# A change to a kernel

A Trainium2 kernel in raw Bass. Each change is traced through the code before it is run; then its result is given, and at the end why.

## The inputs

From the reference program:

~~~python
D_MODEL = 2048
BATCH = 1
SEQ = 256
DEPTH = 2
N_A = DEPTH // 2
N_B = DEPTH - N_A
CHUNK = 128
D_A = D_MODEL
G_A = 16
GD_A = D_A // G_A
N_HEADS = 16
HEAD_DIM = 128
D_B = N_HEADS * HEAD_DIM
BLOCK_Q = 128
D_FF = 5632
CONV_W = 3
EPS = 1e-6
kernel_name = "yoco_gmlp_stickbreaking_hybrid"
_drawn_inputs = setup_inputs
def setup_inputs(seed: int = 0) -> dict:
    key = jax.random.key(seed)
    ks = jax.random.split(key, 24)
    f32 = jnp.float32
    def nrm(k, shape, scale):
        return jax.random.normal(k, shape, f32) * scale
    def gain(k, shape):
        return 1.0 + 0.02 * jax.random.normal(k, shape, f32)
    return {
        "x": jax.random.normal(ks[0], (BATCH, SEQ, D_MODEL), f32),
        "pre_mix_g": gain(ks[1], (DEPTH, D_MODEL)),
        "post_mix_g": gain(ks[2], (DEPTH, D_MODEL)),
        "pre_ffn_g": gain(ks[3], (DEPTH, D_MODEL)),
        "post_ffn_g": gain(ks[4], (DEPTH, D_MODEL)),
        "a_w_in": nrm(ks[5], (N_A, D_MODEL, 2 * D_A), D_MODEL ** -0.5),
        "a_v_norm_g": gain(ks[6], (N_A, D_A)),
        "a_w_spatial": nrm(ks[7], (N_A, G_A, CHUNK, CHUNK), CHUNK ** -0.5),
        "a_b_spatial": gain(ks[8], (N_A, G_A, CHUNK)),
        "a_w_out": nrm(ks[9], (N_A, D_A, D_MODEL), D_A ** -0.5),
        "kv_norm_g": gain(ks[10], (D_MODEL,)),
        "w_k": nrm(ks[11], (D_MODEL, D_B), D_MODEL ** -0.5),
        "w_v": nrm(ks[12], (D_MODEL, D_B), D_MODEL ** -0.5),
        "b_w_q": nrm(ks[13], (N_B, D_MODEL, D_B), D_MODEL ** -0.5),
        "b_w_o": nrm(ks[14], (N_B, D_B, D_MODEL), D_B ** -0.5),
        "ffn_w_up": nrm(ks[15], (DEPTH, D_MODEL, 2 * D_FF), D_MODEL ** -0.5),
        "ffn_conv_w": nrm(ks[16], (DEPTH, CONV_W, 2 * D_FF), CONV_W ** -0.5),
        "ffn_conv_b": nrm(ks[17], (DEPTH, 2 * D_FF), 0.02),
        "ffn_w_down": nrm(ks[18], (DEPTH, D_FF, D_MODEL), D_FF ** -0.5),
    }
def setup_inputs(seed=0):
    import zlib
    import numpy as np
    out = dict(_drawn_inputs(seed))
    spreads = {}
    factors = {'post_ffn_g': 3.572, 'a_v_norm_g': 16.501, 'a_b_spatial': 11.111, 'kv_norm_g': 86.701}
    for name, (base, spread) in spreads.items():
        noise = np.random.default_rng([zlib.crc32(name.encode()), seed]).standard_normal(out[name].shape)
        drawn = base * np.exp(spread * noise) if base else spread * noise
        out[name] = __import__('jax').numpy.asarray(drawn.astype(out[name].dtype))
    for name, factor in factors.items():
        out[name] = (out[name] * factor).astype(out[name].dtype)
    return out
~~~

## The kernel

This version passes the check below. Parts that the changes do not touch are left out, as marked.

~~~python
from contextlib import ExitStack
import concourse.bass as bass
from concourse import mybir
ALU = mybir.AluOpType
ACT = mybir.ActivationFunctionType
AX = mybir.AxisListType
F32 = mybir.dt.float32
F32R = mybir.dt.float32r
P = 128
BLK = 512
UK = 2
RING = 4
EPS = 1e-6
HI, LO = 0, 1
# ... lines 15 to 17 left out
        self.w, self.starts, self.step, self.pairs = w, starts, step, pairs
        self.units = w.shape[0] // (UK * P)
        self.first = before.end if before else 0
        self.block0 = before.block_end if before else 0
        self.end = self.first + 2 * pairs * self.units
        self.block_end = self.block0 + 2 * pairs
# ... lines 24 to 27 left out
def build_trunk(nc, x, pre_mix_g, post_mix_g, pre_ffn_g, post_ffn_g, a_w_in, a_v_norm_g, a_w_spatial,
                a_b_spatial, a_w_out, kv_norm_g, w_k, w_v, b_w_q, b_w_o, ffn_w_up, ffn_conv_w,
                ffn_conv_b, ffn_w_down, out):
    _, T, D = x.shape
    NH = T // P
    KT = D // P
    G = a_w_spatial.shape[1]
    FF = ffn_w_down.shape[1]
    FT = FF // P
    HEADS = w_k.shape[1] // P
    NB = D // BLK
    TB = BLK // P
    FP = FF // BLK
    TAPS = ffn_conv_w.shape[1]
    PAD = TAPS - 1
    ATT = T + P
    STEPS = HEADS // 2
    LAST = NB - 1
    SCALE = float(P) ** -0.5
    assert T == 2 * P and G == KT and HEADS == KT and a_w_spatial.shape[2] == P
    gate_v = Phase(None, a_w_in[0], (D, D + BLK), 2 * BLK, NB // 2)
    gate_u = Phase(gate_v, a_w_in[0], (0, BLK), 2 * BLK, NB // 2)
    a_out = Phase(gate_u, a_w_out[0], (0, BLK), 2 * BLK, NB // 2)
    up0 = Phase(a_out, ffn_w_up[0], (0, FF), BLK, FP)
    down0 = Phase(up0, ffn_w_down[0], (0, BLK), 2 * BLK, NB // 2)
    q_in = Phase(down0, b_w_q[0], (0, BLK), 2 * BLK, NB // 2)
    k_in = Phase(q_in, w_k, (0, BLK), 2 * BLK, NB // 2)
    v_in = Phase(k_in, w_v, (0, BLK), 2 * BLK, NB // 2)
    b_out = Phase(v_in, b_w_o[0], (0, BLK), 2 * BLK, NB // 2)
# ... lines 57 to 59 left out
    UP, DOWN = (up0, up1), (down0, down1)
    NORMED = (a_out, down0, b_out, down1)
# ... lines 62 to 67 left out
    def place(name, shape, dtype, start):
        return nc.alloc_sbuf_tensor_at(name, [shape[0], *shape[1:]], dtype, offset=start)
    def sb(name, shape, dtype=F32):
# ... lines 71 to 73 left out
        return place(name, shape, dtype, region(size))
    KB = 1024
    h = sb("h", [P, NH, D])
    raw = sb("raw", [P, RING, UK, BLK])
    w_hi = sb("w_hi", [P, RING, UK, BLK], F32R)
    w_lo = sb("w_lo", [P, RING, UK, BLK], F32R)
    x_at = region(32 * KB)
    x_parts = place("x_parts", [P, KT, 2, T], F32R, x_at)
    post_gain = place("post_gain", [P, D], F32, x_at)
    mixed = place("mixed", [P, NB, NH, BLK], F32, x_at + 16 * KB)
    att = place("att", [P, HEADS, ATT], F32, x_at)
    log_beta = place("log_beta", [P, 2, ATT], F32, x_at + 24 * KB)
    att_exp = place("att_exp", [P, 2, ATT], F32, x_at + 27 * KB)
    arena = region(FT * 2 * T * 4)
    u_t = place("u_t", [P, KT, T], F32, arena)
    v_nat = place("v_nat", [P, NH, G, P], F32, arena + 16 * KB)
    mix_parts = place("mix_parts", [P, KT, 2, T], F32R, arena + 32 * KB)
    ws_t = place("ws_t", [P, G, P], F32, arena + 64 * KB)
# ... lines 92 to 99 left out
    g_parts = place("g_parts", [P, FT, 2, T], F32R, arena)
    val = place("val", [P, NH, D], F32, arena)
    q_t = place("q_t", [P, HEADS, T], F32, arena + 16 * KB)
    k_t = place("k_t", [P, HEADS, T], F32, arena + 32 * KB)
    kv_parts = place("kv_parts", [P, KT, 2, T], F32R, arena + 48 * KB)
    kv_raw = place("kv_raw", [P, KT, 2, T], F32, arena + 48 * KB)
    o_parts = place("o_parts", [P, KT, 2, T], F32R, arena + 16 * KB)
# ... lines 107 to 120 left out
    diag = place("diag", [P, NH, P], F32, conv_at)
    junk = place("junk", [P, NH, BLK], F32, silu_at)
    ident = sb("ident", [P, P])
    ones_r = sb("ones_r", [P, P], F32R)
    later = sb("later", [P, P], F32R)
    ones = sb("ones", [P, P])
    row_scale = sb("row_scale", [P, T])
    mask = sb("mask", [P, P])
    NGAIN = 5 * KT
    gains = sb("gains", [P, NGAIN])
# ... lines 131 to 142 left out
    PRE_GAIN = (0, 2 * KT, KT, 3 * KT)
    KV_GAIN = 4 * KT
    KV_NORM = 2
    with ExitStack() as ctx:
        ps = ctx.enter_context(nc.psum_tensor("ps", [P, 8, BLK], F32))
        def sem(name):
            return ctx.enter_context(nc.semaphore(name))
        x_loaded = [sem(f"x_loaded{c}") for c in range(NB)]
# ... lines 151 to 169 left out
        unit_hi = sem("unit_hi")
        unit_split = sem("unit_split")
        unit_used = sem("unit_used")
        evacuated = sem("evacuated")
# ... lines 174 to 180 left out
        group_ready = sem("group_ready")
# ... lines 182 to 185 left out
        h_new = [sem(f"h_new{half}") for half in range(NH)]
# ... lines 187 to 189 left out
        diag_ready = sem("diag_ready")
        row_spread = sem("row_spread")
        row_ready = sem("row_ready")
        combined = sem("combined")
        x_turned = sem("x_turned")
        x_hi_ready = sem("x_hi_ready")
        x_ready = sem("x_ready")
        kv_kept = sem("kv_kept")
# ... lines 198 to 203 left out
        g_ready = sem("g_ready")
# ... lines 205 to 210 left out
        summed = sem("summed")
        weighted = sem("weighted")
        o_hi_ready = sem("o_hi_ready")
# ... lines 214 to 227 stand in the diff
        WEIGHTED = [28, 28, 29, 29, 31, 31, 34, 34]
        OUT_SLOT = [32, 32, 33, 33, 35, 35, 38, 38]
        def weighted_bank(j):
            return 4 + j % 4
        def kv_tiles(b):
            return range(KT * (b - 1) // (NB - 1), KT * b // (NB - 1))
# ... lines 234 to 238 left out
        def _(sp):
            def load_stream(c):
                sp.dma_start(h[:, :, c * BLK:(c + 1) * BLK], x[0, :, c * BLK:(c + 1) * BLK].rearrange(
                    "(a p) d -> p a d", p=P)).then_inc(x_loaded[c], 16)
            def load_pair(ph, i, fresh=False):
                for hb in range(2):
                    for u in range(ph.units):
# ... lines 246 to 248 left out
                        if not (fresh and k < RING):
                            sp.wait_ge(unit_split, i * (2 * ph.units) + (ph.first + k - RING + 1))
# ... lines 251 to 265 left out
        def _(pool):
# ... lines 267 to 311 left out
            for s, ph in enumerate(NORMED):
                if s == 2:
                    for j in range(STEPS):
                        pool.wait_ge(weights_ready, j + 1)
                        for c in (0, T):
                            heads = att[:, 2 * j:2 * j + 2, c:c + P]
                            last = pool.affine_select(out=heads, in_=heads, compare_op=ALU.is_gt, fill=0.0, base=0,
# ... lines 319 to 330 left out
        def _(act):
            def units(base, a, b):
                for k in range(a, b):
                    slot = k % RING
                    if isinstance(base, int):
                        act.wait_ge(raw_loaded[slot], 16 * ((base + k) // RING + 1))
                    else:
                        act.wait_ge(raw_loaded[slot], base_loads[0] + 16 * (k // RING + 1))
                    if not isinstance(base, int) or base + k >= RING:
                        act.wait_ge(unit_used, base + (k - RING + 1))
                    act.copy(w_hi[:, slot, :, :], raw[:, slot, :, :]).then_inc(unit_hi, 1)
            base_loads = [None]
            def copy_low(block_no, used, bank, scale=None):
                act.wait_ge(unit_used, used)
                act.wait_ge(evacuated, block_no)
                src = ps[:, bank:bank + TB, T:2 * T]
                ins = act.copy(low[:, :, :], src) if scale is None else act.mul(low[:, :, :], src, scale)
# ... lines 348 to 354 stand in the diff
                    if half == 0:
# ... lines 356 to 362 stand in the diff
                    for half in range(NH):
                        act.wait_ge(h_new[half], NB * (t - 1) + c + 1)
                    act.wait_ge(squared, NH * NB * t)
                else:
                    act.wait_ge(x_loaded[c], 16)
                if t + c:
                    act.wait_ge(pre_squared, NB * t + c)
                for half in range(NH):
                    last = act.activation(junk[:, half, :], h[:, half, c * BLK:(c + 1) * BLK], ACT.Square,
                                          accum_out=stream_sq[:, half, c:c + 1])
                last.then_inc(pre_squared, 1)
            def x_high(t, tiles):
                for k in tiles:
                    act.wait_ge(x_turned, KT * t + k + 1)
# ... lines 377 to 389 stand in the diff
                          ).then_inc(mix_gains_loaded, 16)
            act.preload_act_table_set("gelu_apprx_tanh_and_others")
            act.dma_start(gain_rows[2 * KT:4 * KT, :], pre_ffn_g.rearrange("l (k p) -> (l k) p", p=P)
# ... lines 393 to 407 stand in the diff
            x_high(0, range(2, TB))
            units(0, 1, 2)
            square_stream(0, 0)
            x_high(0, range(TB, 2 * TB))
            units(0, 2, 3)
            square_stream(0, 1)
            x_high(0, range(2 * TB, 3 * TB))
            units(0, 3, RING + 2)
            x_high(0, range(3 * TB, KT))
            square_stream(0, 2)
            square_stream(0, 3)
            units(0, RING + 2, gate_v.units)
# ... lines 420 to 429 stand in the diff
                act.wait_ge(combined, b + 1)
                tiles = u_t[:, b * TB:(b + 1) * TB, :]
                act.activation(tiles, tiles, ACT.Gelu_apprx_tanh).then_inc(u_ready, 1)
            U = gate_v.units
# ... lines 434 to 472 left out
            for b in range(1, NB):
                units(a_out.unit(b), 0, RING)
                square(0, b - 1)
                units(a_out.unit(b), RING, U)
# ... lines 477 to 483 stand in the diff
                act.wait_ge(conv_step, 3 * ff_block + 3)
                if not isinstance(j, int) or j:
                    act.wait_ge(gated, j)
                act.activation(silu[:, :, :], conv[:, :, :], ACT.Silu).then_inc(silu_ready, 1)
            def ffn_high(layer, i):
                act.wait_ge(gated, i + layer * FP + 1)
                act.copy(g_parts[:, bass.ds(i * TB, TB), HI, :], conv[:, :, :]).then_inc(g_hi_ready, 1)
# ... lines 491 to 526 left out
            for ph in (q_in, k_in):
                for b in range(NB):
# ... lines 529 to 531 left out
                    done, bank = ph.block0 + b - 1, column_bank((b + 1) % 2)
                    scaled = (ph is q_in) or b == 0
                    copy_low(done, ph.unit(b), bank, SCALE if scaled else None)
                    units(ph.unit(b), RING, RING + 2)
                    if ph is q_in:
                        kv_high(kv_tiles(b))
# ... lines 538 to 546 stand in the diff
                act.wait_ge(scored, j + 1)
                if j:
                    act.wait_ge(att_dve, 4 * (j - 1) + 3)
                act.activation(att_log[:, :, :], ps[:, 4:6, 0:ATT], ACT.Abs).then_inc(att_act, 1)
                act.wait_ge(att_act, 4 * j + 1)
                act.activation(att_log[:, :, :], att_log[:, :, :], ACT.Exp, scale=-1.0).then_inc(att_act, 1)
                act.wait_ge(att_act, 4 * j + 2)
                act.activation(att_log[:, :, :], att_log[:, :, :], ACT.Ln, bias=1.0).then_inc(att_act, 1)
            def att_split(j):
# ... lines 556 to 558 left out
                act.copy(sp_hi[:, :, :], att_sp[:, :, :]).then_inc(att_act, 1)
# ... lines 560 to 593 left out
        def _(dve):
            def units(base, a, b):
                for k in range(a, b):
                    slot = k % RING
                    dve.wait_ge(unit_hi, base + (k + 1))
                    dve.tensor_tensor(w_lo[:, slot, :, :], raw[:, slot, :, :], w_hi[:, slot, :, :].bitcast(F32),
                                      ALU.subtract).then_inc(unit_split, 1)
# ... lines 601 to 605 left out
            def add_low(to, low_no, bank, scale=None):
                dve.wait_ge(low_copied, low_no)
                src = ps[:, bank:bank + TB, 0:T]
                if scale is None:
                    dve.tensor_tensor(to, src, low[:, :, :], ALU.add).then_inc(evacuated, 1)
                else:
                    dve.scalar_tensor_tensor(out=to, in0=src, scalar=scale, in1=low[:, :, :],
                                             op0=ALU.mult, op1=ALU.add).then_inc(evacuated, 1)
            def scale_tokens(to, block_no, low_no):
                dve.wait_ge(evacuated, block_no + 1)
                dve.tensor_tensor(to, to, row_scale[:, :].unsqueeze(1).to_broadcast([P, TB, T]), ALU.mult
# ... lines 617 to 626 stand in the diff
                return last
            def begin_post_norm(s):
                dve.wait_ge(squared, NH * (NB * s + LAST))
                link(dve.tensor_reduce(post_sum[:, :], block_sq[:, :, 0:LAST], AX.X, ALU.add))
                link(dve.tensor_scalar(post_base[:, :], post_sum[:, :], 1.0 / D, EPS, ALU.mult, ALU.add))
            def post_norm(s, half):
                dve.wait_ge(squared, NH * (NB * s + LAST) + half + 1)
                dve.tensor_scalar(post_mean[:, half:half + 1], block_sq[:, half, LAST:NB], 1.0 / D,
                                  post_base[:, half:half + 1], ALU.mult, ALU.add).then_inc(post_meaned, 1)
                last = gain_block(s, LAST, (half,))
                if half == 0:
                    link(last)
            def update_stream(s, c, half):
                dve.wait_ge(post_scaled, NH * s + half + 1)
                if half or c < LAST:
                    dve.wait_ge(evacuated, NORMED[s].block_end - 1 + c // LAST)
                hc = h[:, half, c * BLK:(c + 1) * BLK]
                dve.scalar_tensor_tensor(out=hc, in0=mixed[:, c, half, :],
                                         scalar=post_scale[:, half:half + 1], in1=hc,
                                         op0=ALU.mult, op1=ALU.add).then_inc(h_new[half], 1)
# ... lines 647 to 651 left out
            def pre_diagonals(t):
                dve.wait_ge(pre_scaled, t + 1)
                for half in range(NH):
                    last = dve.tensor_scalar(diag[:, half, :], ident[:, :], pre_scale[:, half:half + 1], None, ALU.mult)
# ... lines 656 to 678 stand in the diff
                    c = PRE_GAIN[t] + k
# ... lines 680 to 685 stand in the diff
                    dve.scalar_tensor_tensor(out=kv_parts[:, k, LO, :], in0=kv_raw[:, k, LO, :],
                                             scalar=gains[:, KV_GAIN + k:KV_GAIN + k + 1],
                                             in1=kv_parts[:, k, HI, :].bitcast(F32),
                                             op0=ALU.mult, op1=ALU.subtract).then_inc(kv_ready, 1)
            link(dve.memset(conv_in[:, :, 0:PAD], 0.0))
            dve.wait_ge(gains_turned, 1)
            dve.tensor_copy(gains[:, 0:2 * KT], ps[:, 3, 0:2 * KT]).then_inc(gains_ready, 1)
# ... lines 693 to 773 left out
            def group_low(g2):
                dve.wait_ge(group_hi, g2 + 1)
                dve.tensor_tensor(mix_parts[:, 2 * g2:2 * g2 + 2, LO, :],
                                  gate_place(g2).rearrange("p (g t) -> p g t", g=2),
                                  mix_parts[:, 2 * g2:2 * g2 + 2, HI, :].bitcast(F32), ALU.subtract
                                  ).then_inc(group_ready, 1)
# ... lines 780 to 795 left out
            for b in range(1, NB):
                units(a_out.unit(b), 0, RING)
                gain_block(0, b - 1)
                units(a_out.unit(b), RING, U)
            dve.wait_ge(taps_ready, 1)
# ... lines 801 to 809 stand in the diff
                for m in range(TB):
                    tile = i * TB + (part * FT + m)
                    w = conv_cols[:, layer, tap, bass.ds(tile, 1)]
                    src = conv_in[:, m, tap:tap + T]
# ... lines 814 to 820 left out
            def ffn_block(layer, i, part, base, a, e):
# ... lines 822 to 827 left out
                if part:
                    dve.wait_ge(silu_ready, i + (layer * FP + 1))
# ... lines 830 to 945 left out
            for c in range(NB):
                update_stream(3, c, 0)
            post_norm(3, 1)
            for c in range(NB):
                update_stream(3, c, 1)
# ... lines 951 to 958 stand in the diff
                        slot = k % RING
                        pe.wait_ge(unit_split, i * (2 * ph.units) + (ph.first + k + 1))
                        pe.wait_ge(ready, first_ready + UK * u + UK)
                        if u == 0:
                            pe.wait_ge(evacuated, i * 2 + (ph.block0 + hb - 1))
                            if t is not None and hb:
                                pe.wait_ge(row_ready, t + 1)
                        for m in range(TB):
                            for kk in range(UK):
                                kt = UK * u + kk
                                first, last = kt == 0, kt == KT - 1
                                pe.matmul(ps[:, bank + m, :], w_hi[:, slot, kk, m * P:(m + 1) * P],
                                          src[:, kt, :, :].rearrange("p a t -> p (a t)"), start=first, stop=False,
                                          skip_group_check=True)
# ... lines 973 to 1034 stand in the diff
                if u == 1:
                    turn(t, range(8, 12))
# ... lines 1037 to 1049 stand in the diff
            turn(0, range(0, 4))
            pe.wait_ge(gains_ready, 1)
            tokens_out(gate_v, 0, x_parts, x_ready, lambda u: UK * u + UK, t=0)
            pe.wait_ge(spatial_masked, 1)
            pe.wait_ge(row_ready, 1)
            for g in range(G):
                tr = pe.transpose(ps[:, 4 + g // 4, (g % 4) * P:(g % 4 + 1) * P], ws_nat[:, g, :], ident[:, :])
            tr.then_inc(spatial_turned, 1)
            for hb in range(2):
                tokens_out_block(gate_v, 1, hb, x_parts, x_ready, lambda u: UK * u + UK)
                if hb == 0:
# ... lines 1061 to 1067 left out
                    tr = pe.transpose(ps[:, 6, 0:NGAIN], gain_rows[0:NGAIN, :], ident[0:NGAIN, 0:NGAIN])
                    tr.then_inc(taps_turned, 1)
# ... lines 1070 to 1074 left out
            pe.wait_ge(evacuated, gate_u.block_end - 1)
            for g2 in range(G // 2):
                if g2 == 4:
                    pe.wait_ge(evacuated, gate_u.block_end)
                bank = mixing_bank(g2)
                bias = bias_parts[:, 2 * g2:2 * g2 + 2, :].unsqueeze(2).to_broadcast([2, 2, NH, P])
                pe.matmul(ps[:, bank, :].rearrange("p (g a t) -> p g a t", g=2, a=NH), ones_r[0:2, :], bias,
                          start=True, stop=False, skip_group_check=True)
                for j in range(4):
                    g, chunk = 2 * g2 + j // 2, j % 2
                    mm = pe.matmul(ps[:, bank, j * P:(j + 1) * P], v_nat[:, chunk, g, :], ws_t[:, g, :],
# ... lines 1086 to 1107 stand in the diff
                    pe.wait_ge(combined, NB + 2 * FP + 2 * NB)
                    if j:
                        pe.wait_ge(att_dve, 4 * (j - 1) + 3)
                    for a in range(2):
                        hd = 2 * j + a
                        pe.matmul(ps[:, 4 + a, 0:T], k_t[:, hd, 0:P], q_t[:, hd, :], start=True, stop=True)
                        mm = pe.matmul(ps[:, 4 + a, T:ATT], k_t[:, hd, P:T], q_t[:, hd, P:T], start=True, stop=True)
                    mm.then_inc(scored, 1)
                def sum_later(j):
# ... lines 1117 to 1120 left out
                    for part in (sp_hi, sp_lo):
                        pe.matmul(early, later[:, :], part[:, :, 0:T], start=(part is sp_hi), stop=False,
                                  skip_group_check=True)
                        pe.matmul(early[:, :, P:T], ones_r[:, :], part[:, :, T:ATT], start=False,
                                  stop=(part is sp_lo), skip_group_check=True)
                        mm = pe.matmul(ps[:, 7, 0:T].rearrange("p (a t) -> p a t", a=2), later[:, :],
                                       part[:, :, T:ATT], start=(part is sp_hi), stop=(part is sp_lo),
                                       skip_group_check=True)
                    mm.then_inc(summed, 1)
                def weight_values(j):
                    pe.wait_ge(evacuated, v_in.block0 + j // 2 + 1)
                    pe.wait_ge(att_ready, STEPS)
                    if j >= 4:
                        pe.wait_ge(o_ready, j - 3)
                    bank = weighted_bank(j)
                    for a in range(2):
# ... lines 1137 to 1139 left out
                        mm = pe.matmul(ps[:, bank, a * T + P:(a + 1) * T], val[:, 1, hd * P:(hd + 1) * P],
                                       att[:, hd, T:ATT], start=False, stop=True, skip_group_check=True)
                    mm.then_inc(weighted, 1)
                for n in range(V_UNITS + b_out.units - RING):
                    b, u = n // U, n % U
                    hb = b % 2
                    pe.wait_ge(unit_split, v_in.first + n + 1)
# ... lines 1147 to 1158 stand in the diff
                    j = step_at(n, SCORES)
                    if j is not None:
                        score(j)
# ... lines 1162 to 1171 stand in the diff
def kernel(**inputs):
    import numpy as np
    import concourse.bacc as bacc
# ... lines 1175 to 1185 left out
~~~

## The check

Each version is built for the chip and then run in the instruction-level simulator with its race detector on. The run must end, and the outputs must be finite and agree with the reference within bounds. A version can fail by a data race, a semaphore race, a deadlock, NaN or inf, wrong values, a read of memory that it has not written, or a refusal by the build. The simulator fills memory that was never written with NaN and refuses most reads of bytes that still belong to an earlier tile.

## Change 1, to the kernel above

~~~diff
--- before.py
+++ after.py
@@ -214,14 +214,37 @@
         o_ready = sem("o_ready")
         dve_order = sem("dve_order")
         stored = sem("stored")
-        def token_bank(ph, h_):
-            return 2 * h_ + (4 if ph is a_out else 0)
+        def token_bank(ph, h_, half):
+            if ph in NORMED and h_:
+                return (2, 7)[half]
+            return 2 * h_ + half + (4 if ph is a_out else 0)
         def mixing_bank(g2):
             return (g2 + 4) % 8
         def column_bank(h_, flip=0):
             return 4 * ((h_ + flip) % 2)
         def turned(k):
             return ps[:, 4 + k % 4, 0:T]
+        EARLY = 3
+        SPLIT_TILES = UK * EARLY
+        def slot_parts(n):
+            if n < EARLY:
+                return [(UK * n + j, 0) for j in range(UK)]
+            if n < 2 * EARLY:
+                return [(UK * (n - EARLY) + j, 1) for j in range(UK)]
+            return [(n, None)]
+        def slot_place(n, j):
+            bank = ps[:, 4 + n % 3, :]
+            return bank[:, j * P:(j + 1) * P] if n < 2 * EARLY else bank[:, 0:T]
+        def slot_tokens(half):
+            return slice(0, T) if half is None else slice(half * P, (half + 1) * P)
+        def row_bank(t):
+            return 7 if t else 4
+        def x_base(t):
+            return 0 if t == 0 else KT + (KT + SPLIT_TILES) * (t - 1)
+        def x_whole(t, k):
+            return x_base(t) + k + 1 + (SPLIT_TILES if t else 0)
+        def x_slot(t, n):
+            return x_base(t) + (UK * (n + 1) if n < 2 * EARLY else n + 1 + SPLIT_TILES)
         SCORES, SUMS, SOFTPLUS, SPLIT, WEIGHTS = 2, 5, 6, 7, 9
         STREAM_BEFORE = [0, 2, 3, 4]
         V_UNITS = NB * v_in.units
@@ -348,7 +371,6 @@
                 ins.then_inc(low_copied, 1)
             def square(s, b, halves=range(NH)):
                 ph = NORMED[s]
-                bank = token_bank(ph, b % 2)
                 for half in halves:
                     if s + b and half == 0:
                         act.wait_ge(squared, NH * (NB * s + b))
@@ -356,7 +378,7 @@
                         act.wait_ge(half_done, NB * s + b + 1)
                     else:
                         act.wait_ge(unit_used, ph.unit(b + 1))
-                    act.activation(junk[:, half, :], ps[:, bank + half, :], ACT.Square,
+                    act.activation(junk[:, half, :], ps[:, token_bank(ph, b % 2, half), :], ACT.Square,
                                    accum_out=block_sq[:, half, b:b + 1]).then_inc(squared, 1)
             def square_stream(t, c):
                 if t:
@@ -377,13 +399,22 @@
                     c = PRE_GAIN[t] + k
                     act.activation(x_parts[:, k, HI, :], turned(k), ACT.Copy, scale=gains[:, c:c + 1]
                                    ).then_inc(x_hi_ready, 1)
+            def slot_high(t, slots):
+                for n in slots:
+                    act.wait_ge(x_turned, KT * t + n + 1)
+                    for j, (k, half) in enumerate(slot_parts(n)):
+                        c = PRE_GAIN[t] + k
+                        act.activation(x_parts[:, k, HI, slot_tokens(half)], slot_place(n, j), ACT.Copy,
+                                       scale=gains[:, c:c + 1]).then_inc(x_hi_ready, 1)
+            def slot_keep(t, slots):
                 if t == KV_NORM:
-                    for k in tiles:
-                        act.wait_ge(x_ready, KT * t + k + 1)
-                        act.copy(kv_raw[:, k, LO, :], turned(k)).then_inc(kv_kept, 1)
+                    for n in slots:
+                        act.wait_ge(x_ready, x_slot(t, n))
+                        for j, (k, half) in enumerate(slot_parts(n)):
+                            act.copy(kv_raw[:, k, LO, slot_tokens(half)], slot_place(n, j)).then_inc(kv_kept, 1)
             def kv_high(tiles):
                 for k in tiles:
-                    act.wait_ge(kv_kept, k + 1)
+                    act.wait_ge(kv_kept, SPLIT_TILES + k + 1)
                     act.activation(kv_parts[:, k, HI, :], kv_raw[:, k, LO, :], ACT.Copy,
                                    scale=gains[:, KV_GAIN + k:KV_GAIN + k + 1]).then_inc(kv_hi_ready, 1)
             act.dma_start(gain_rows[0:2 * KT, :], pre_mix_g.rearrange("l (k p) -> (l k) p", p=P)
@@ -393,15 +424,38 @@
                           ).then_inc(gains_loaded, 16)
             act.dma_start(gain_rows[4 * KT:5 * KT, :], kv_norm_g.rearrange("(k p) -> k p", p=P)).then_inc(gains_loaded, 16)
             def turn_and_split(t, ph):
-                units(ph.first, RING - 1, RING)
-                for c in (0, 1, 2):
-                    x_high(t, range(c * TB, (c + 1) * TB))
-                    square_stream(t, c)
+                slot_high(t, (2,))
+                slot_keep(t, (0,))
+                units(ph.first, 2, 3)
+                slot_high(t, (3,))
+                slot_keep(t, (1,))
+                units(ph.first, 3, RING)
+                slot_high(t, (4,))
+                slot_keep(t, (2, 3))
+                slot_high(t, (5,))
                 units(ph.first, RING, RING + 1)
-                square_stream(t, NB - 1)
+                slot_keep(t, (4,))
+                slot_high(t, (6, 7))
+                slot_keep(t, (5, 6))
+                square_stream(t, 0)
                 units(ph.first, RING + 1, RING + 2)
-                x_high(t, range((NB - 1) * TB, KT))
-                units(ph.first, RING + 2, ph.units)
+                square_stream(t, 1)
+                slot_high(t, (8,))
+                slot_keep(t, (7,))
+                slot_high(t, (9,))
+                slot_keep(t, (8, 9))
+                square_stream(t, 2)
+                units(ph.first, RING + 2, RING + 3)
+                slot_high(t, (10, 11))
+                slot_keep(t, (10,))
+                square_stream(t, 3)
+                slot_high(t, (12,))
+                slot_keep(t, (11, 12))
+                slot_high(t, (13, 14))
+                slot_keep(t, (13, 14))
+                slot_high(t, (15,))
+                slot_keep(t, (15,))
+                units(ph.first, RING + 3, ph.units)
             act.wait_ge(gains_ready, 1)
             x_high(0, range(0, 2))
             units(0, 0, 1)
@@ -420,10 +474,9 @@
             def gelu_v(b):
                 act.wait_ge(unit_used, gate_v.unit(b + 1))
                 act.wait_ge(pre_scaled, 1)
-                bank = token_bank(gate_v, b % 2)
                 for half in range(NH):
                     last = act.activation(v_nat[:, half, b * TB:(b + 1) * TB, :].rearrange("p g d -> p (g d)"),
-                                          ps[:, bank + half, :], ACT.Gelu_apprx_tanh,
+                                          ps[:, token_bank(gate_v, b % 2, half), :], ACT.Gelu_apprx_tanh,
                                           scale=pre_scale[:, half:half + 1])
                 last.then_inc(evacuated, 1)
             def gelu_u(b):
@@ -477,7 +530,8 @@
             act.wait_ge(taps_ready, 1)
             def after_normed(s, nxt):
                 square(s, LAST, (0,))
-                units(nxt.first, 0, RING - 1)
+                units(nxt.first, 0, 2)
+                slot_high(s + 1, (0, 1))
                 square(s, LAST, (1,))
                 turn_and_split(s + 1, nxt)
             def ffn_gate_silu(ff_block, j):
@@ -538,9 +592,9 @@
                     units(ph.unit(b), RING + 2, U)
             def copy_value(b):
                 act.wait_ge(unit_used, v_in.unit(b + 1))
-                bank = token_bank(v_in, b % 2)
                 for half in range(NH):
-                    last = act.activation(val[:, half, b * BLK:(b + 1) * BLK], ps[:, bank + half, :], ACT.Copy,
+                    last = act.activation(val[:, half, b * BLK:(b + 1) * BLK],
+                                          ps[:, token_bank(v_in, b % 2, half), :], ACT.Copy,
                                           scale=pre_scale[:, half:half + 1])
                 last.then_inc(evacuated, 1)
             def att_softplus_log(j):
@@ -617,10 +671,9 @@
                                   ).then_inc(combined, 1)
             def gain_block(s, b, halves=range(NH)):
                 dve.wait_ge(post_gain_loaded, 16 * (s + 1))
-                bank = token_bank(NORMED[s], b % 2)
                 for half in halves:
                     dve.wait_ge(squared, NH * (NB * s + b) + half + 1)
-                    last = dve.tensor_tensor(mixed[:, b, half, :], ps[:, bank + half, :],
+                    last = dve.tensor_tensor(mixed[:, b, half, :], ps[:, token_bank(NORMED[s], b % 2, half), :],
                                              post_gain[:, b * BLK:(b + 1) * BLK], ALU.mult)
                     if half == NH - 1:
                         last.then_inc(evacuated, 1)
@@ -656,23 +709,31 @@
                 last.then_inc(diag_ready, 1)
             def turn_and_split(t, ph):
                 update_stream(t - 1, 0, 1)
+                slot_low(t, (2,))
+                update_stream(t - 1, 1, 1)
+                slot_low(t, (3,))
                 units(ph.first, 1, 2)
-                x_low(t, range(0, TB))
-                update_stream(t - 1, 1, 1)
-                units(ph.first, 2, RING - 1)
-                x_low(t, range(TB, 2 * TB))
+                slot_low(t, (4,))
+                units(ph.first, 2, 3)
+                slot_low(t, (5,))
+                slot_low(t, (6, 7))
+                units(ph.first, 3, RING)
+                update_stream(t - 1, 2, 0)
                 update_stream(t - 1, 2, 1)
-                units(ph.first, RING - 1, RING)
+                slot_low(t, (8, 9))
+                update_stream(t - 1, 3, 0)
                 update_stream(t - 1, 3, 1)
-                x_low(t, range(2 * TB, 3 * TB))
-                units(ph.first, RING, RING + 2)
+                units(ph.first, RING, RING + 1)
+                slot_low(t, (10, 11))
+                units(ph.first, RING + 1, RING + 2)
+                slot_low(t, (12, 13))
                 pre_means(t)
-                x_low(t, range(3 * TB, KT))
+                slot_low(t, (14, 15))
                 pre_diagonals(t)
                 units(ph.first, RING + 2, ph.units)
             def copy_row_scale(t):
                 dve.wait_ge(row_spread, t + 1)
-                dve.tensor_copy(row_scale[:, :], ps[:, 4, 0:T]).then_inc(row_ready, 1)
+                dve.tensor_copy(row_scale[:, :], ps[:, row_bank(t), 0:T]).then_inc(row_ready, 1)
             def x_low(t, tiles):
                 for k in tiles:
                     dve.wait_ge(x_hi_ready, KT * t + k + 1)
@@ -680,6 +741,16 @@
                     dve.scalar_tensor_tensor(out=x_parts[:, k, LO, :], in0=turned(k), scalar=gains[:, c:c + 1],
                                              in1=x_parts[:, k, HI, :].bitcast(F32),
                                              op0=ALU.mult, op1=ALU.subtract).then_inc(x_ready, 1)
+            def slot_low(t, slots):
+                for n in slots:
+                    for j, (k, half) in enumerate(slot_parts(n)):
+                        at_tokens = slot_tokens(half)
+                        dve.wait_ge(x_hi_ready, x_slot(t, n) - len(slot_parts(n)) + j + 1)
+                        c = PRE_GAIN[t] + k
+                        dve.scalar_tensor_tensor(out=x_parts[:, k, LO, at_tokens], in0=slot_place(n, j),
+                                                 scalar=gains[:, c:c + 1],
+                                                 in1=x_parts[:, k, HI, at_tokens].bitcast(F32),
+                                                 op0=ALU.mult, op1=ALU.subtract).then_inc(x_ready, 1)
             def kv_low(tiles):
                 for k in tiles:
                     dve.wait_ge(kv_hi_ready, k + 1)
@@ -801,9 +872,10 @@
             def after_normed(s, nxt):
                 begin_post_norm(s)
                 post_norm(s, 0)
-                for c in range(NB):
-                    update_stream(s, c, 0)
+                update_stream(s, 0, 0)
+                update_stream(s, 1, 0)
                 units(nxt.first, 0, 1)
+                slot_low(s + 1, (0, 1))
                 post_norm(s, 1)
                 turn_and_split(s + 1, nxt)
             def ffn_taps(layer, i, part, tap, ff_block):
@@ -951,8 +1023,55 @@
         @block.tensor
         def _(pe):
             U = gate_v.units
-            def columns_out(ph, i, src, ready, first_ready, flip=0, t=None):
-                for hb in range(2):
+            def early_columns(bank, u, src, half):
+                tokens = slice(half * P, (half + 1) * P)
+                for m in range(TB):
+                    to = ps[:, bank + m, :].rearrange("p (a t) -> p a t", a=2)
+                    for kk in range(UK):
+                        kt = UK * u + kk
+                        pe.matmul(to[:, :, tokens], w_hi[:, u, kk, m * P:(m + 1) * P], src[:, kt, :, tokens],
+                                  start=(kt == 0 and half == 0), stop=False, skip_group_check=True)
+                        if half == NH - 1:
+                            mm = pe.matmul(ps[:, bank + m, 0:T], w_lo[:, u, kk, m * P:(m + 1) * P],
+                                           src[:, kt, HI, :], start=False, stop=False, skip_group_check=True)
+                if half == NH - 1:
+                    mm.then_inc(unit_used, 1)
+            def first_columns(ph, t):
+                bank = column_bank(0)
+                pe.wait_ge(evacuated, ph.block0 - 1)
+                for u in range(EARLY):
+                    pe.wait_ge(unit_hi, ph.first + u + 1)
+                    pe.wait_ge(x_ready, x_slot(t, u))
+                    early_columns(bank, u, x_parts, 0)
+                    if u:
+                        turn_slots(t, (EARLY + u - 1,))
+                for u in range(EARLY):
+                    pe.wait_ge(unit_split, ph.first + u + 1)
+                    pe.wait_ge(x_ready, x_slot(t, EARLY + u))
+                    early_columns(bank, u, x_parts, 1)
+                    turn_slots(t, ((5,), (6, 7), (8,))[u])
+                for u in range(EARLY, ph.units):
+                    slot = u % RING
+                    pe.wait_ge(unit_split, ph.first + u + 1)
+                    for m in range(TB):
+                        for kk in range(UK):
+                            kt = UK * u + kk
+                            if m == 0:
+                                pe.wait_ge(x_ready, x_whole(t, kt))
+                            pe.matmul(ps[:, bank + m, :], w_hi[:, slot, kk, m * P:(m + 1) * P],
+                                      x_parts[:, kt, :, :].rearrange("p a t -> p (a t)"), start=False, stop=False,
+                                      skip_group_check=True)
+                            mm = pe.matmul(ps[:, bank + m, 0:T], w_lo[:, slot, kk, m * P:(m + 1) * P],
+                                           x_parts[:, kt, HI, :], start=False, stop=kt == KT - 1,
+                                           skip_group_check=True)
+                        if u == EARLY and m == 1:
+                            turn_slots(t, (9,))
+                    mm.then_inc(unit_used, 1)
+                    turn_slots(t, {3: (10, 11), 4: (12, 13), 5: (14, 15)}.get(u, ()))
+                    if u == 6:
+                        spread(t)
+            def columns_out(ph, i, src, ready, first_ready, flip=0, t=None, blocks=range(2)):
+                for hb in blocks:
                     bank = column_bank(hb, flip)
                     for u in range(ph.units):
                         k = hb * ph.units + u
@@ -973,62 +1092,76 @@
                                 mm = pe.matmul(ps[:, bank + m, 0:T], w_lo[:, slot, kk, m * P:(m + 1) * P],
                                                src[:, kt, HI, :], start=False, stop=last, skip_group_check=True)
                         mm.then_inc(unit_used, 1)
-                        if t is not None and hb == 0:
-                            turn_rest(t, u)
-            def tokens_out_half(ph, hb, u, half, src, bank):
+            def tokens_out_half(ph, hb, u, half, src):
                 slot = (hb * ph.units + u) % RING
                 t0 = half * P
                 for kk in range(UK):
                     kt = UK * u + kk
                     first, last = kt == 0, kt == UK * ph.units - 1
-                    to = ps[:, bank + half, :]
+                    to = ps[:, token_bank(ph, hb, half), :]
                     pe.matmul(to, src[:, kt, HI, t0:t0 + P], w_hi[:, slot, kk, :], start=first, stop=False)
                     pe.matmul(to, src[:, kt, HI, t0:t0 + P], w_lo[:, slot, kk, :], start=False, stop=False)
                     mm = pe.matmul(to, src[:, kt, LO, t0:t0 + P], w_hi[:, slot, kk, :], start=False, stop=last)
                 return mm
-            def tokens_out_unit(ph, hb, u, src, bank):
-                tokens_out_half(ph, hb, u, 0, src, bank)
-                tokens_out_half(ph, hb, u, 1, src, bank).then_inc(unit_used, 1)
-            def last_units(ph, i, hb, src, ready, count, bank):
+            def tokens_out_unit(ph, hb, u, src):
+                tokens_out_half(ph, hb, u, 0, src)
+                tokens_out_half(ph, hb, u, 1, src).then_inc(unit_used, 1)
+            def last_units(ph, i, hb, src, ready, count, t=None):
                 for u in range(ph.units - RING, ph.units):
                     pe.wait_ge(unit_split, i * (2 * ph.units) + (ph.first + hb * ph.units + u + 1))
                     pe.wait_ge(ready, count(u))
-                    mm = tokens_out_half(ph, hb, u, 0, src, bank)
+                    mm = tokens_out_half(ph, hb, u, 0, src)
                 mm.then_inc(half_done, 1)
                 for u in range(ph.units - RING, ph.units):
-                    tokens_out_half(ph, hb, u, 1, src, bank).then_inc(unit_used, 1)
-            def tokens_out(ph, i, src, ready, count, t=None):
+                    tokens_out_half(ph, hb, u, 1, src).then_inc(unit_used, 1)
+                    if t is not None and u == ph.units - 2:
+                        pe.wait_ge(evacuated, ph.block_end - 1)
+                        turn_slots(t, (0, 1))
+                if t is not None:
+                    turn_slots(t, (2,))
+            def tokens_out(ph, i, src, ready, count, t=None, turn_next=None):
                 for hb in range(2):
-                    tokens_out_block(ph, i, hb, src, ready, count, t if hb == 0 else None)
-            def tokens_out_block(ph, i, hb, src, ready, count, t=None):
-                bank = token_bank(ph, hb)
+                    tokens_out_block(ph, i, hb, src, ready, count, t if hb == 0 else None,
+                                     turn_next if hb else None)
+            def tokens_out_block(ph, i, hb, src, ready, count, t=None, turn_next=None):
                 for u in range(ph.units - RING if ph in NORMED else ph.units):
                     pe.wait_ge(unit_split, i * (2 * ph.units) + (ph.first + hb * ph.units + u + 1))
                     pe.wait_ge(ready, count(u))
                     if u == 0 and not (ph is gate_v and isinstance(i, int) and i == 0):
                         pe.wait_ge(evacuated, i * 2 + (ph.block0 + hb - 1))
-                    tokens_out_unit(ph, hb, u, src, bank)
+                    tokens_out_unit(ph, hb, u, src)
                     if t is not None:
                         turn_rest(t, u)
                 if ph in NORMED:
-                    last_units(ph, i, hb, src, ready, count, bank)
+                    last_units(ph, i, hb, src, ready, count, turn_next)
             def turn(t, tiles):
                 for k in tiles:
                     if k % TB == 0:
-                        if t:
-                            for half in range(NH):
-                                pe.wait_ge(h_new[half], NB * (t - 1) + k // TB + 1)
-                        else:
-                            pe.wait_ge(x_loaded[k // TB], 16)
+                        pe.wait_ge(x_loaded[k // TB], 16)
                     if k >= 4:
-                        if t == KV_NORM:
-                            pe.wait_ge(kv_kept, k - 4 + 1)
-                        else:
-                            pe.wait_ge(x_ready, KT * t + k - 4 + 1)
+                        pe.wait_ge(x_ready, k - 4 + 1)
                     for half in range(NH):
                         tr = pe.transpose(turned(k)[:, half * P:(half + 1) * P], h[:, half, k * P:(k + 1) * P],
                                           ident[:, :])
                     tr.then_inc(x_turned, 1)
+            def turn_slots(t, slots):
+                for n in slots:
+                    if n >= 3:
+                        pe.wait_ge(x_ready, x_slot(t, n - 3))
+                        if t == KV_NORM:
+                            pe.wait_ge(kv_kept, x_slot(t, n - 3) - x_base(t))
+                    for j, (k, half) in enumerate(slot_parts(n)):
+                        for a in ((0, 1) if half is None else (half,)):
+                            pe.wait_ge(h_new[a], NB * (t - 1) + k // TB + 1)
+                            c = a * P if half is None else j * P
+                            tr = pe.transpose(ps[:, 4 + n % 3, c:c + P], h[:, a, k * P:(k + 1) * P], ident[:, :])
+                    tr.then_inc(x_turned, 1)
+            def spread(t):
+                pe.wait_ge(diag_ready, t + 1)
+                for half in range(NH):
+                    mm = pe.matmul(ps[:, row_bank(t), half * P:(half + 1) * P], ones[:, :], diag[:, half, :],
+                                   start=True, stop=True)
+                mm.then_inc(row_spread, 1)
             def turn_rest(t, u):
                 if u == 0:
                     turn(t, range(4, 8))
@@ -1037,13 +1170,7 @@
                 if u == 3:
                     turn(t, range(12, KT))
                 if u == 6:
-                    if t == KV_NORM:
-                        pe.wait_ge(kv_kept, KT - 3)
-                    pe.wait_ge(diag_ready, t + 1)
-                    for half in range(NH):
-                        mm = pe.matmul(ps[:, 4, half * P:(half + 1) * P], ones[:, :], diag[:, half, :],
-                                       start=True, stop=True)
-                    mm.then_inc(row_spread, 1)
+                    spread(t)
             pe.wait_ge(constants, 8)
             pe.wait_ge(mix_gains_loaded, 16)
             pe.transpose(ps[:, 3, 0:2 * KT], gain_rows[0:2 * KT, :], ident[0:2 * KT, 0:2 * KT]).then_inc(gains_turned, 1)
@@ -1086,22 +1213,25 @@
                                    start=False, stop=(j == 3), skip_group_check=True)
                 mm.then_inc(group_mixed, 1)
             pe.wait_ge(group_gated, 4)
-            with pe.Fori(0, a_out.pairs) as i:
-                tokens_out(a_out, i, mix_parts, group_ready, lambda u: u + 1)
+            tokens_out(a_out, 0, mix_parts, group_ready, lambda u: u + 1)
+            tokens_out(a_out, 1, mix_parts, group_ready, lambda u: u + 1, turn_next=1)
             for layer in range(2):
                 t = 1 + 2 * layer
-                turn(t, range(0, 4))
-                columns_out(UP[layer], 0, x_parts, x_ready, KT * t, t=t)
+                def g_count(u):
+                    return layer * FP + (UK * u + 1) // TB + 1
+                first_columns(UP[layer], t)
+                columns_out(UP[layer], 0, x_parts, x_ready, x_whole(t, -1), t=t, blocks=(1,))
                 with pe.Fori(1, FP) as i:
-                    columns_out(UP[layer], i, x_parts, x_ready, KT * t)
-                with pe.Fori(0, DOWN[layer].pairs) as i:
-                    tokens_out(DOWN[layer], i, g_parts, g_ready, lambda u: layer * FP + (UK * u + 1) // TB + 1)
+                    columns_out(UP[layer], i, x_parts, x_ready, x_whole(t, -1))
+                tokens_out(DOWN[layer], 0, g_parts, g_ready, g_count)
                 if layer == 1:
+                    tokens_out(DOWN[layer], 1, g_parts, g_ready, g_count)
                     break
-                turn(2, range(0, 4))
-                columns_out(q_in, 0, x_parts, x_ready, KT * 2, t=2)
+                tokens_out(DOWN[layer], 1, g_parts, g_ready, g_count, turn_next=2)
+                first_columns(q_in, 2)
+                columns_out(q_in, 0, x_parts, x_ready, x_whole(2, -1), t=2, blocks=(1,))
                 with pe.Fori(1, q_in.pairs) as i:
-                    columns_out(q_in, i, x_parts, x_ready, KT * 2)
+                    columns_out(q_in, i, x_parts, x_ready, x_whole(2, -1))
                 with pe.Fori(0, k_in.pairs) as i:
                     columns_out(k_in, i, kv_parts, kv_ready, 0)
                 def score(j):
@@ -1147,12 +1277,12 @@
                     if b < NB:
                         if u == 0:
                             pe.wait_ge(evacuated, v_in.block0 + b - 1)
-                        tokens_out_unit(v_in, hb, u, kv_parts, token_bank(v_in, hb))
+                        tokens_out_unit(v_in, hb, u, kv_parts)
                     else:
                         pe.wait_ge(o_ready, u + 1)
                         if u == 0:
                             pe.wait_ge(evacuated, b_out.block0 - 1)
-                        tokens_out_unit(b_out, 0, u, o_parts, token_bank(b_out, 0))
+                        tokens_out_unit(b_out, 0, u, o_parts)
                     j = step_at(n, SUMS)
                     if j is not None:
                         sum_later(j)
@@ -1162,10 +1292,9 @@
                     for j in range(STEPS):
                         if n == WEIGHTED[j]:
                             weight_values(j)
-                last_units(b_out, 0, 0, o_parts, o_ready, lambda u: u + 1, token_bank(b_out, 0))
+                last_units(b_out, 0, 0, o_parts, o_ready, lambda u: u + 1)
                 tokens_out_block(b_out, 0, 1, o_parts, o_ready, lambda u: u + 1)
-                with pe.Fori(1, b_out.pairs) as i:
-                    tokens_out(b_out, i, o_parts, o_ready, lambda u: u + 1)
+                tokens_out(b_out, 1, o_parts, o_ready, lambda u: u + 1, turn_next=3)
 _INS = ['x', 'pre_mix_g', 'post_mix_g', 'pre_ffn_g', 'post_ffn_g', 'a_w_in', 'a_v_norm_g', 'a_w_spatial',
         'a_b_spatial', 'a_w_out', 'kv_norm_g', 'w_k', 'w_v', 'b_w_q', 'b_w_o', 'ffn_w_up', 'ffn_conv_w',
         'ffn_conv_b', 'ffn_w_down']
~~~

### Trace

1. Hunks in diff order.
- Helpers: `token_bank` takes `half` and puts odd NORMED blocks in banks 2 and 7. New `slot_parts`, `slot_place` (banks 4 to 6), `row_bank` (7 for t>0), `x_base`, `x_whole`, `x_slot`.
- ACT: `square`, `gelu_v`, `copy_value` use the new bank call. `slot_high`/`slot_keep` replace `x_high` for t>0. `kv_high` waits `SPLIT_TILES + k + 1`. `turn_and_split` is reordered. `after_normed` puts `slot_high(s + 1, (0, 1))` before `square(s, LAST, (1,))`.
- DVE: `gain_block` bank call, `turn_and_split` reordered, `copy_row_scale` bank, `slot_low`. `after_normed` does two half-0 updates, unit 0 and `slot_low(s + 1, (0, 1))` before `post_norm(s, 1)`.
- PE: `early_columns`, `first_columns`, `turn_slots`, `spread`, transposes inside `last_units`, unrolled a_out, down and b_out loops.

2. Counts. Slots 0 to 5 carry two half-tiles each and slots 6 to 15 one whole tile each, so 12+10 = 22 `x_ready` increments per t. `x_base` is 0, 16, 38, 60, which steps by 22. `x_slot(t,5)` = base+12, `x_slot(t,6)` = base+13, `x_whole(t,6)` = base+13 and `x_whole(t,15)` = base+22. `x_turned` still rises 16 per t, once per slot. `kv_kept` ends at 22, and `kv_high(15)` waits 22. The counts agree.

3. PSUM banks. Does `first_columns`, writing banks 0 to 3 after only `evacuated >= ph.block0 - 1`, overwrite the last block's half 0 in bank 2? It also waits `x_slot(t, 0)`, which follows `h_new[0]`, which follows the half-0 square and `gain_block(s, LAST, (0,))` on the in-order DVE. Bank 2 has been read by then. Bank 7 (half 1) is next written by `spread`, behind `diag_ready`, which follows half 1 on DVE. Slots use banks 4 to 6; in a_out, banks 4 and 5 held block 2, and `pe.wait_ge(evacuated, ph.block_end - 1)` covers that. Closed.

4. Written-bits. `early_columns` starts only at kt=0, half 0, which by the Trainium skill's PSUM page clears the bits of the whole bank without clearing data. Half 1 then has start=False onto clear bits and overwrites. The `w_lo` matmul over columns 0:T follows the half-1 `w_hi` matmul for the same m, so both halves are already set and it accumulates. Sums are the same as before.

5. Deadlock, first trip. `last_units` stops after unit 6 for slots 0 and 1, with `unit_used` at nxt.first-1. ACT's `units(nxt.first, 0, 2)` needs nxt.first-3 and nxt.first-2, so it proceeds. Slots 0 and 1 need only `h_new[0] >= NB*(t-1)+1`, from `half_done` and `square(s, LAST, (0,))`. DVE unit 0 needs one `unit_hi`, supplied by then. No cycle there.

6. Deadlock, middle and end.
- Slot 3 on PE needs x_slot 0 and, for t=2, kept 2; ACT does `slot_keep((0,))` after slot 2.
- Slot 7 needs slot 4 kept; ACT reaches it after units 4, which needs `unit_used` first+1 from half 1 of unit 0, already issued.
- Slot 8 (k=8) needs `h_new` 3 in both halves; DVE's `update_stream(t - 1, 2, ·)` comes after units 3, all reachable.
- Slots 14 and 15 need slots 11 and 12 low and kept, both produced before anything that waits for 14.
- Unit 6 needs the split after `pre_diagonals`, which needs slots 14 and 15, already turned at u==5.
The order closes.

7. Can DVE and ACT read one PSUM bank together? `slot_low` waits `x_slot - len + j + 1`, so at j=0 it needs only the first half-tile's high part, while ACT may be reading the second half-tile of the same bank. The Trainium skill's PSUM page states that two reads from different engines on one bank collide on hardware. Whether the detector flags read against read is not settled by the printed lines. This stays possible.

8. SBUF overlays, since x writes now begin before the post-norm ends. `x_parts` is [P, 16, 2, 256] of 4-byte elements at `x_at`, so tile k occupies 2k to 2k+2 KiB. `mixed` is at `x_at + 16 * KB`, 4 KiB per c, so c=0 lies under tiles 8 and 9, and c=3 under tiles 14 and 15. Are late half-0 updates overwritten there? DVE finishes updates c=0, 1 and 2 in both halves before slot 8 can be turned, since tile 8 needs `h_new` 3; tiles 12 to 15 need all four. Mixed closes.

9. `post_gain` is at `x_at` itself: [P, 2048] F32, 8 KiB, lying under tiles 0 to 3. Does anyone read it after `slot_high(s + 1, (0, 1))`? Slots 0 and 1 are half-tiles 0, 1 and 2, 3 for tokens 0 to 127. Tile 3 occupies 6 to 8 KiB, which is `post_gain` columns 1536 to 2047. HI for tokens 0 to 127 overwrites columns 1536 to 1663, and LO overwrites 1792 to 1919.

10. The remaining reader is `post_norm(s, 1)`, which calls `gain_block(s, LAST, (1,))`, whose operand is `post_gain[:, b * BLK:(b + 1) * BLK]` with b=3: columns 1536 to 2047. On DVE the order is `slot_low(s + 1, (0, 1))` and then `post_norm(s, 1)`. Moreover `gain_block` waits for `square` of half 1, which ACT issues after `slot_high(s + 1, (0, 1))`. Hence the read always comes after both writes.

11. Did the old order protect this? The removed ACT text did `square(s, LAST, (1,))` before any `x_high`. Old tile 0 also needed `h_new[1]`, which needs half 1's post-norm. All gain reads therefore preceded all x writes. Does anything reload the row in between? `gain_block` waits `post_gain_loaded, 16 * (s + 1)`, already satisfied for half 0, so no new load is awaited.

12. Is it an unordered access? The ACT HI write reaches DVE through `x_hi_ready`, so that access is ordered. The half-0 read is ordered before the writes through `h_new`, the transposes and `x_turned`. The bytes are finite, and last written through `x_parts`. On a chip the effect falls on values.

13. Size. For tokens 128 to 255, 128 columns are multiplied by the high part of h times its gain instead of `post_mix_g` near 1, and another 128 by the tiny low remainder, nearly zero. That replaces `mixed[:, 3, 1, ...]` on half of the last block, which `update_stream(s, 3, 1)` adds into h. It recurs at s = 0, 1 and 2, with the post-FFN gain near 3.6 at s = 1, so the error is far above rounding.

14. Weighing. The overwritten `post_gain` is certain on every schedule. The shared-bank read of step 7 is only a possible complaint. The semaphore counts and waiting order hold. The forecast is a run that ends with outputs outside the bounds.

Verdict before the run: it gives wrong values (chance of passing: 4 in 100).

### Result

The version failed with a data race.

~~~text
PsumBankConflict: PSUM bank conflict (core 0): DVE READ(ps) and the earlier Activation READ(ps) both use PSUM bank 4, partitions 0-31, and nothing orders them: the earlier instruction is Activation instruction #160 and engine DVE is only synchronized with Activation instructions through #159.
Prior Instruction I-2532 : ACT Activation out=[dt.float32r@x_parts_53_set+512:[[8192, 128], [1, 128]]] in=[dt.float32@ps_set+2176:[[4096, 128], [1, 128]], 0, dt.float32@gains_97_set+33:[[80, 128], [1, 1]], 0] func=ActivationFunctionType.Copy  update:S[x_hi_ready]++1
Current Instruction I-4633 : DVE TensorScalarPtr wait:S[x_hi_ready]>=17 out=[dt.float32r@x_parts_53_set+256:[[8192, 128], [1, 128]]] in=[dt.float32@ps_set+2048:[[4096, 128], [1, 128]], dt.float32@gains_97_set+32:[[80, 128], [1, 1]], dt.float32@x_parts_53_set:[[8192, 128], [1, 128]]] op0=AluOpType.mult reverse0=False op1=AluOpType.subtract reverse1=False apply_transpose=False is_tensor_scalar_addr=False is_scalar_tensor_tensor=True is_tensor_tensor_scan=False negate_second_output=False  update:S[x_ready]++1
~~~

## Trying a fix

Step 7 found it: DVE I-4633, freed by `x_hi_ready>=17`, reads bank 4 while Activation I-2532 (#160), which raises the count to 18, still reads there. Waiting for `x_slot(t, n)` orders every slot. Steps 9 to 11 also hold: slot 1 must follow the half-1 `post_gain` read.

~~~diff
--- before.py
+++ after.py
@@ -532,6 +532,8 @@
                 square(s, LAST, (0,))
                 units(nxt.first, 0, 2)
-                slot_high(s + 1, (0, 1))
+                slot_high(s + 1, (0,))
                 square(s, LAST, (1,))
+                act.wait_ge(evacuated, NORMED[s].block_end)
+                slot_high(s + 1, (1,))
                 turn_and_split(s + 1, nxt)
             def ffn_gate_silu(ff_block, j):
@@ -746,5 +748,5 @@
                     for j, (k, half) in enumerate(slot_parts(n)):
                         at_tokens = slot_tokens(half)
-                        dve.wait_ge(x_hi_ready, x_slot(t, n) - len(slot_parts(n)) + j + 1)
+                        dve.wait_ge(x_hi_ready, x_slot(t, n))
                         c = PRE_GAIN[t] + k
                         dve.scalar_tensor_tensor(out=x_parts[:, k, LO, at_tokens], in0=slot_place(n, j),
@@ -876,6 +878,7 @@
                 update_stream(s, 1, 0)
                 units(nxt.first, 0, 1)
-                slot_low(s + 1, (0, 1))
+                slot_low(s + 1, (0,))
                 post_norm(s, 1)
+                slot_low(s + 1, (1,))
                 turn_and_split(s + 1, nxt)
             def ffn_taps(layer, i, part, tap, ff_block):
~~~

DVE now starts a slot only after both Activation reads of its bank. Activation writes tile 3 only once `evacuated` counts the half-1 `gain_block`, so `post_gain` survives. That wait closes no cycle: `gain_block` needs only the half-1 square, issued earlier, and slot 1 is consumed in `first_columns`. Slot order and counts stay. The remaining risk lies in left-out lines or another overlap that the first message hid. Chance of passing: 82 in 100.

The patched version passed the check.

The patched version passed, but it was not run on a chip. The threshold is a cure; the `post_gain` hunks went in with it, so no run tested them alone. They delay all of slot 1, though of its tiles 2 and 3 only tile 3 overlaps the unread columns: part of the early start is lost. "`gain_block` needs only the half-1 square" omits `post_gain_loaded`, already met; "both Activation reads" means the two of `slot_high` in slots 0 to 5; slots 6 to 15 have one.

## Why change 1 failed

The deciding rule is the Trainium skill's PSUM page: two engines may not access one bank and quadrant at once, reads and disjoint columns included; on a chip it measures such reads as `PSUM_COLLISION`. Before the change, `turned(k)` gave consecutive tiles different banks through `4 + k % 4`, so a per-tile wait was enough. `slot_keep` already waits for the whole slot.

The trace in hindsight. Step 7 found the pair, then left it: "Whether the detector flags read against read is not settled by the printed lines." The PSUM page that the step cites counts reads against reads as a collision, and the result files the conflict as a data race. The step already had the wait short of the whole slot, so the pair should have been taken as a failure.

Step 14 then called it "only a possible complaint" and ranked a later effect on values above it. The conflict comes at t=1, slot 0, before any wrong output can be compared. Its forecast of a run that ends is therefore false, and its "waiting order hold" fits the deadlock checks but not the wait in `slot_low`. In step 2, "steps by 22" holds only from t=1 on: t=0 still counts 16.

Steps 9 to 11 hold by the code: slot 1 overwrites part of `post_gain` columns 1536 to 2047 before half 1 reads them. The wrong values were not run. The patched version lacks this fault, because the high and low writes of slot 1 now follow the half-1 `gain_block`.

To carry over. When a change packs two tiles that had separate PSUM banks into one bank, check that each per-tile wait covers the other engine's accesses to that bank in the same quadrants, reads included, even at disjoint columns.
